# A change to a kernel

A Trainium2 kernel in raw Bass. Each change is traced through the code before it is run; then its result is given, and at the end why.

## The inputs

From the reference program:

~~~python
D_MODEL = 1024
BATCH = 1
SEQ = 256
DEPTH = 2
GRID_W = 64
CTX_LEN = 256
ATTN_HEADS = 4
ATTN_HEAD_DIM = 64
ATTN_V_DIM = 2 * ATTN_HEAD_DIM
ATTN_WIDTH = ATTN_HEADS * ATTN_V_DIM
QK_WIDTH = ATTN_HEADS * 2 * ATTN_HEAD_DIM
POOL_WINDOWS = (2, 4, 8, 16)
POOL_WIDTH = D_MODEL // 4
POOL_GROUP = POOL_WIDTH // len(POOL_WINDOWS)
CONV_WIDTH = D_MODEL // 4
CONV_KERNEL = 31
CONV_PAD = CONV_KERNEL // 2
MIX_WIDTH = ATTN_WIDTH + POOL_WIDTH + CONV_WIDTH
IN_WIDTH = 2 * QK_WIDTH + ATTN_WIDTH + POOL_WIDTH + 2 * CONV_WIDTH
SPLITS = (QK_WIDTH, 2 * QK_WIDTH, 2 * QK_WIDTH + ATTN_WIDTH,
          2 * QK_WIDTH + ATTN_WIDTH + POOL_WIDTH,
          2 * QK_WIDTH + ATTN_WIDTH + POOL_WIDTH + CONV_WIDTH)
FFN_HIDDEN = ((8 * D_MODEL + 3 * 256 - 1) // (3 * 256)) * 256
ROPE_THETA = 10000.0
EPS = 1e-6
BLOCK_Q = 128
HEAD_DIM = 64
MLA_HEADS = D_MODEL // 2 // HEAD_DIM
MLA_NOPE = 64
MLA_ROPE = 32
MLA_QK = MLA_NOPE + MLA_ROPE
MLA_V = HEAD_DIM
Q_BLOCK = 128
def setup_inputs(seed=0):
    out = dict(first_inputs(seed))
    for name, value in second_inputs(seed + 1).items():
        if name != "x":
            out[name + "_2"] = value
    return out
def setup_inputs(seed=0):
    import zlib
    import numpy as np
    out = dict(_drawn_inputs(seed))
    spreads = {}
    factors = {'norm1_g': 6.968,
     'q_norm_g': 8.0,
     'k_norm_g': 8.0,
     'lambda_q1': 4.4,
     'lambda_k1': 7.047,
     'subln_g': 7.154,
     'pool_scale': 8.0,
     'conv_dw_b': 8.0,
     'conv_ln_g': 8.0,
     'conv_ln_b': 8.0,
     'norm2_g': 5.604,
     'attn_norm_2': 6.51,
     'g_cq_2': 8.0,
     'g_ckv_2': 8.0,
     'g_mla_q_2': 8.0,
     'g_mla_k_2': 8.0,
     'g_dil_q_2': 8.0,
     'g_dil_k_2': 8.0,
     'ffn_norm_2': 2.938,
     'conv_b_2': 6.028,
     'lambda_q2': 8.0}
    for name, (base, spread) in spreads.items():
        noise = np.random.default_rng([zlib.crc32(name.encode()), seed]).standard_normal(out[name].shape)
        drawn = base * np.exp(spread * noise) if base else spread * noise
        out[name] = __import__('jax').numpy.asarray(drawn.astype(out[name].dtype))
    for name, factor in factors.items():
        out[name] = (out[name] * factor).astype(out[name].dtype)
    return out
~~~

## The kernel

This version passes the check below. Parts that the changes do not touch are left out, as marked.

~~~python
import math
from contextlib import ExitStack
import numpy as np
import concourse.bass as bass
from concourse import mybir
F32 = mybir.dt.float32
F32R = mybir.dt.float32r
I32 = mybir.dt.int32
ACT = mybir.ActivationFunctionType
ALU = mybir.AluOpType
AXX = mybir.AxisListType.X
P = 128
T = 256
# ... lines 14 to 55 left out
def shape_constants():
    c = {}
    c["ident"] = np.eye(P)
    c["ones"] = np.ones((P, P))
    bo = np.zeros((P, P))
# ... lines 61 to 84 stand in the diff
        hi = np.clip(t + w - w // 2, 0, T)
        rc[64 * (g % 2):64 * (g % 2) + 64, g // 2, :] = 1.0 / (hi - lo)
    b1 = np.concatenate([cs, sn, rc.reshape(P, 2 * T)], axis=1)
    rel = np.arange(512) - 255
    n = np.abs(rel)
    large = 8 + (np.log(np.maximum(n, 1).astype(np.float32) / np.float32(8))
# ... lines 91 to 104 left out
        self.t, self.free = t, []
# ... lines 106 to 108 left out
    def get(self):
        assert self.avail, "no buffer is free"
        return self.avail.pop(0)
    def give(self, b, *freed_by):
        b.free = list(freed_by)
        self.avail.append(b)
def flat(events):
    out = []
    for e in events:
        if isinstance(e, (list, tuple)):
            out += flat(e)
        elif e is not None:
            out.append(e)
    return out
# ... lines 123 to 126 left out
class Memory:
    def __init__(self, nc, banks):
        VT, NV = vec_table()
        cur = [-(-nc.sbuf_base // 32) * 32]
        def sb(name, shape, dt=F32):
            n = int(np.prod(shape[1:])) * 4
            off = cur[0]
            cur[0] += -(-n // 32) * 32
            return nc.alloc_sbuf_tensor_at(name, shape, dt, offset=off)
# ... lines 136 to 146 left out
        self.banks = banks
# ... lines 148 to 154 left out
        self.raw = [sb(f"raw{i}", [P, SLOT]) for i in range(NRAW)]
        self.wh, self.wl, self.st = [], [], []
        for i in range(2 * NSPLIT):
            align(0)
            w, name = ((self.wh, "wh"), (self.wl, "wl"))[i % 2]
            w.append(sb(f"{name}{i // 2}", [P, SLOT], F32R))
# ... lines 161 to 167 stand in the diff
        self.amod = sb("amod", [P, 2, 2, 16])
        self.csil = sb("csil", [P, 8, 32])
        self.sub2 = sb("sub2", [P, 2])
        self.nlam = sb("nlam", [P, 2])
        self.qs = sb("qs", [P, 16])
        self.tmp = [sb(f"tmp{i}", [P, 512]) for i in range(8)]
        align(0)
# ... lines 175 to 182 stand in the diff
        self.qT1 = {s: ra(f"q1{s}", [P, 4, T]) for s in "xc"}
        self.kT1 = ra("k1", [P, 4, 512])
# ... lines 185 to 198 left out
        self.cosx, self.sinx, self.rcnt = self.rope1[:, 0, :], self.rope1[:, 1, :], self.rope1[:, 2:4, :]
# ... lines 200 to 209 left out
        self.q2 = r2("q2", [96, 8, T])
# ... lines 211 to 215 left out
        self.krr = r2("krr", [96, T])
# ... lines 217 to 221 left out
        self.ropeC, self.ropeS = rx("ropeC", [96, T]), rx("ropeS", [96, T])
# ... lines 223 to 225 left out
IN_FIRST = ("m G", "", "G m", "m G", "G", "G h", "m x t", "m", "c m m", "m h", "S m h N s m", "A m m", "m",
            "s m t T h m Z Y t O h h", "h O s m m", "O m", "O m", "", "m", "m")
IN_SECOND = ("K P s s", "m P", "K S m", "x", "N h m h A m", "Z P s s", "m h m", "", "t O m", "", "m O", "")
# ... lines 229 to 234 stand in the diff
        self.order, self.record, self.count = [], [], {}
        self.banks, self.tmps, self.stats = Bufs(M.banks), Bufs(M.tmp), Bufs(M.st)
# ... lines 237 to 242 left out
        self.info, self.before = {}, {}
    def ev(self, sem, by=1):
        self.count[sem] = self.count.get(sem, 0) + by
        return Ev(sem, self.count[sem])
    def step(self, name, **data):
        self.order.append((name, {k: as_now(v) for k, v in data.items()}))
# ... lines 249 to 365 left out
def plan_program(M, pieces):
    p = Plan(M, pieces)
    ev, step, banks, tmps, stats, take = p.ev, p.step, p.banks, p.tmps, p.stats, p.take
# ... lines 369 to 371 left out
        for _ in range(min(n, len(bg))):
            bg.pop(0)()
    class Norm:
# ... lines 375 to 377 left out
        def add(self, pair, ready, single=False):
# ... lines 379 to 441 left out
        def apply(self, upto):
            first = len(self.toks)
            us, t_us = [], []
# ... lines 445 to 466 left out
    t_b1, t_pw, t_lam = ev("ld_b1", 16), ev("ld_poolw", 16), ev("ld_lam", 16)
    for n, dst, src, t in ((2, M.xT["c"][:, :, :], "ctxT", t_x["c"]), (8, M.xT["x"][:, :, :], "xT", t_x["x"]),
# ... lines 469 to 471 left out
        p.before.setdefault(n, []).append(
            lambda dst=dst, src=src, t=t: step("load", dst=dst, src=src, t=t))
# ... lines 474 to 489 left out
    def mod_end(l, cb, m, t_m):
        b2 = banks.get()
        t, t_s = ev("mm"), [ev("modT") for _ in range(4 if cb in (0, 2) else 2)]
# ... lines 493 to 502 left out
        for _ in range(n):
# ... lines 504 to 509 left out
    pp_free = []
    kv_free, q_free, pc_free, aT_free, e_free = [], {"x": [], "c": []}, {"x": [], "c": []}, [], [[t_cs], []]
# ... lines 512 to 542 stand in the diff
        return rest
    pending = []
    def run_pending():
# ... lines 546 to 569 left out
    def project1(l, s, part, b, tk):
# ... lines 571 to 596 left out
        elif part == "p":
            t_p, ts = ev("ppad"), [ev("pool") for _ in range(12)]
            step("pool", s=s, b=b, tk=tk, pad_free=ppad_free[s], t_p=t_p, ab_free=list(pp_free),
                 out_free=[pc_free[s], region_free], ts=ts)
# ... lines 601 to 611 left out
        elif part[0] in "qk":
            i = int(part[1])
            if part[0] == "q":
                out, ow = M.qT1[s][:, 2 * i:2 * i + 2, :], [q_free[s], region_free]
# ... lines 616 to 622 stand in the diff
        else:
            i = int(part[1])
            t0 = 0 if s == "c" else 2
            t = ev("vcopy")
            step("vcopy", dst=M.v1[:, t0:t0 + 2, 256 * i:256 * i + 256], b=b, tk=tk, free=flat([kv_free, region_free]),
# ... lines 628 to 630 left out
    def conv_post(l, s):
        m = banks.get()
        t, t_d = ev("mm"), [ev("cdev"), ev("cdev")]
        sq = tmps.get()
# ... lines 635 to 637 left out
        def two():
            v, rs = banks.get(), tmps.get()
            t2, t_ln, t_rs, t_n = ev("mm"), ev("ln"), ev("rs"), ev("cdev")
# ... lines 641 to 652 left out
    def attention1(l, streams):
# ... lines 654 to 685 left out
        def turned(u):
# ... lines 687 to 695 left out
        def values(g):
            s, h, _ = units[2 * g]
            nk, kparts, dst, mix_toks = nk_of[s], kparts_of[s], streams[s], mix_of[s]
# ... lines 699 to 704 left out
            def norm():
                n, rs = banks.get(), tmps.get()
                t2, t_ln, t_rs, t_y = ev("mm"), ev("ln"), ev("rs"), ev("subln")
# ... lines 708 to 768 left out
        bk, seen = {}, set()
# ... lines 770 to 791 left out
    def ffn_down(name, l, s, hid_toks, gate, gate_tok, ready, with_norm, store=None, unscaled=None):
# ... lines 793 to 850 left out
        t_p, t_s, t_e, t_l = ev("lam"), ev("lam"), ev("lamexp"), [ev("lam") for _ in range(6)]
# ... lines 852 to 870 left out
        for _ in gen:
# ... lines 872 to 968 left out
    t_bias, t_rope, small = [], [], {}
# ... lines 970 to 975 left out
    def tables():
        bb, angb, kb = banks.get(), tmps.get(), tmps.get()
        t, t_l = ev("mm"), ev("tab")
        t_d = [ev("tab") for _ in range(18)]
# ... lines 980 to 1009 left out
    def store(ch, ts):
# ... lines 1011 to 1015 left out
    E2, pT2, qs_free = Bufs(M.E2), [Buf(t) for t in M.pT2], []
    s = "x"
    for l in range(2):
        a = H["x"]
        piece1, t2, t_s, toks = n.first_piece(("in2", l, 1), H["c"], M.V(("an", l)), None, a, hfree["x"], [t, t_vec])
        hfree["c"] = [t2]
        rf = list(region_free)
        dil = {}
        def dil_piece(j):
            if j < 4:
# ... lines 1026 to 1032 stand in the diff
                pending.append(fin)
            else:
                b, tk = p.gemm_tok(("in2", l, 3 + j), a, toks)
                x = ev("vcopy")
                step("vcopy", dst=M.vd[:, :, 256 * (j - 4):256 * (j - 4) + 256], b=b, tk=tk, free=rf, t=x)
# ... lines 1038 to 1040 left out
        lo, cq_toks, ck_toks, krr, kq_use, kq = {1: (piece1, t_s)}, [], [], [], [], []
# ... lines 1042 to 1044 left out
        def lora_last():
            f = take(("in2", l, 2))
            bc = banks.get()
            lo[2] = bc, p.gemm(f, 8, 160, [(0, P, 0, bc), (64, 96, T, bc)], a, toks)
            return lo[2][1]
        def lora_norm():
# ... lines 1051 to 1064 stand in the diff
                rq, rk = tmps.get(), tmps.get()
                r_free = (rq.free, rk.free)
                t_ln, t_rs = [ev("ln"), ev("ln")], [ev("rs"), ev("rs")]
                banks.give(nq, t_ln[0])
                banks.give(nkv, t_ln[1])
                us, t_us, c_toks = [], [], []
                for c in range(5):
# ... lines 1072 to 1075 left out
                    tmps.give(u, *c_toks[c])
                    if c == 1:
                        banks.give(ba, t_us[1])
                    if c == 2:
                        tmps.give(rq, t_us[2])
                    if c == 3:
# ... lines 1082 to 1095 stand in the diff
            pending.append(rest)
        q_toks, k_toks, v_toks, qs_toks = [], [], [], []
        uq = []
        def queries(j):
# ... lines 1100 to 1104 left out
            rest = latent_norm(j, b, tk)
            pending.append(lambda: q_toks.append(rest()))
        def latent_norm(u, b, tok):
            sq, xg = tmps.get(), tmps.get()
            t_sq, t_xg = ev("hsq"), ev("hxg")
# ... lines 1110 to 1125 stand in the diff
            return rest
        def mla_values(f):
            for j in range(2):
                b = banks.get()
                t, x = ev("mm"), ev("vcopy")
                step("mla_v", f=f, j=j, b=b, free=b.free, ck_toks=ck_toks, t=t, x=x, rf=rf)
                banks.give(b, x)
                v_toks.append(x)
        def k_part(hp, f):
# ... lines 1135 to 1137 left out
            def rest():
                nb, r = banks.get(), tmps.get()
                tn, t_l, t_r, o1, o2 = ev("mm"), ev("ln"), ev("rs"), ev("k2"), ev("k2")
# ... lines 1141 to 1153 left out
        def heads():
# ... lines 1155 to 1180 left out
            def turned(h):
# ... lines 1182 to 1212 left out
        bk, ukv = [], []
# ... lines 1214 to 1259 left out
        up0, t2, t_s, toks = nrm.first_piece(("up2", l, 0), tail, M.V(("fn", l)), None, H["x"], hfree["x"], [t])
# ... lines 1261 to 1292 left out
    def wait_ge(self, *events):
        for e in flat(events):
            if self.seen.get(e.sem, 0) < e.val:
                self.eng.wait_ge(self.sems[e.sem], e.val)
                self.seen[e.sem] = e.val
    def inc(self, event, by=1):
        self.done[event.sem] = self.done.get(event.sem, 0) + by
        assert self.done[event.sem] == event.val, event.sem
        return self.sems[event.sem], by
def walk(plan, parts):
    for name, data in plan.order:
        if name in parts:
            parts[name](**data)
def tensor_program(pe, on, M, plan):
# ... lines 1307 to 1343 left out
    def mm(out, lhsT, rhs, start, stop):
        return pe.matmul(out, lhsT, rhs, start=start, stop=stop, skip_group_check=True)
    def init(t_cst, **_):
# ... lines 1347 to 1364 left out
    def modend(m, t_m, b, free, t, **_):
        on.wait_ge(t_m, free)
# ... lines 1367 to 1385 stand in the diff
            ins = mm(b.t[:, j * T:j * T + T], M.poolw[:, 2 * l + j, :], M.pc[s][:, j, :], j == 0, True)
        ins.then_inc(*on.inc(t))
    def conv1(s, m, m_free, ready, t, **_):
        on.wait_ge(ready, m_free)
        for j in range(2):
            ins = mm(m.t[:, 0:T], M.ones, M.pc[s][:, 2 + j, :], j == 0, j == 1)
# ... lines 1392 to 1413 left out
    def sub1(sq, a, n, n_free, t, **_):
        on.wait_ge(a, n_free)
        mm(n.t[:, 0:T], M.ones, sq.t[:, 0:T], True, True).then_inc(*on.inc(t))
# ... lines 1417 to 1423 stand in the diff
        mm(nq.t[:, 0:T], M.ones, s1.t[:, T:2 * T], False, False)
# ... lines 1425 to 1432 stand in the diff
        on.wait_ge(free)
        for k in range(2):
# ... lines 1435 to 1455 left out
    def mla_k2(sq, x, nb, nb_free, tn, **_):
        on.wait_ge(x, nb_free)
        mm(nb.t[0:96, :], M.ones[0:96, 0:96], sq.t[0:96, :], True, True).then_inc(*on.inc(tn))
    def sc2(mla, u, bs, free, ready, ts, **_):
        on.wait_ge(ready, free[0])
        for n in range(4):
            qt, i = (n % 2, n // 2) if mla else (n // 2, n % 2)
            o, sl, p0 = bs[i].t[:, T * qt:T * qt + T], slice(qt * P, qt * P + P), 64 * i
# ... lines 1464 to 1489 left out
def scalar_program(act, on, M, plan, io):
# ... lines 1491 to 1504 left out
    def rsqrt(r, src, n, scale, t_ln, t_rs):
        np_ = src.shape[0]
# ... lines 1507 to 1509 left out
    def init(t_vec, t_cst, t_c, t_cs, z, **_):
# ... lines 1511 to 1530 left out
    def nroot(b, r, r_free, t, t_ln, t_rs, **_):
        on.wait_ge(t, r_free)
# ... lines 1533 to 1549 left out
    def hn1(b, tok, gain, sq, sq_free, xg, xg_free, np_, t_sq, t_xg, **_):
        on.wait_ge(tok, sq_free)
# ... lines 1552 to 1557 stand in the diff
    def qn2(u, s, out_free, t_s, t_ln, t_rs, **_):
        on.wait_ge(t_s, out_free)
        c = M.qs[:, 4 * u:4 * u + 4]
        fn(c, s.t[:, 0:4], ACT.Ln, bias=M.vcol("eps96")).then_inc(*on.inc(t_ln))
        on.wait_ge(t_ln)
        fn(c, c, ACT.Exp, scale=-0.5).then_inc(*on.inc(t_rs))
    def sig(b, tk, sg, free, t, **_):
# ... lines 1565 to 1569 left out
    def poolproj(l, s, b, t, t_x, **_):
# ... lines 1571 to 1574 left out
    def vcopy(dst, b, tk, free, t, **_):
        on.wait_ge(tk, free)
        fn(dst, b.t[:, :].rearrange("p (a c) -> p a c", a=2), ACT.Copy).then_inc(*on.inc(t))
    def conv1(s, sq, sq_free, t_d, a, **_):
        on.wait_ge(t_d, sq_free)
        fn(sq.t[:, :], M.pc[s][:, 2:4, :].rearrange("p a t -> p (a t)"), ACT.Square).then_inc(*on.inc(a))
    def conv2(v, rs, rs_free, t, t_ln, t_rs, **_):
        on.wait_ge(t, rs_free)
# ... lines 1583 to 1597 left out
    def val1(o, sq, sq_free, t, a, **_):
        on.wait_ge(t, sq_free)
        fn(sq.t[:, 0:T], o.t[:, 0:T], ACT.Square).then_inc(*on.inc(a))
    def sub1(h, n, rs, rs_free, dst, split_to, split_free, t, t_ln, t_rs, t_y, p_, **_):
        on.wait_ge(t, rs_free)
        rsqrt(rs, n.t[:, 0:T], T, 1.0 / 128, t_ln, t_rs)
        if p_:
            on.wait_ge(t_y, split_free)
            fn(split_to[0][:, h, :], dst, ACT.Copy).then_inc(*on.inc(p_[0]))
# ... lines 1607 to 1615 left out
    def hidsplit(i, y, ready, free, t, **_):
# ... lines 1617 to 1619 left out
    def lambdas(lsum, t_s, t_e, **_):
        on.wait_ge(t_s)
        fn(lsum.t[:, 4:8], lsum.t[:, 0:4], ACT.Exp).then_inc(*on.inc(t_e))
    def tables(t_d, t_sin, **_):
# ... lines 1624 to 1630 stand in the diff
        kr = bk[2].t[64:96, T:2 * T]
        for i in range(2):
            on.wait_ge(kq_free[i])
            fn(kq[i].t[64:96, :].rearrange("p (a t) -> p a t", a=2), kr.unsqueeze(1).to_broadcast([32, 2, T]),
               ACT.Square).then_inc(*on.inc(k_sq[i]))
        on.wait_ge(xg_free)
        fn(xg.t[64:96, 0:T], kr, ACT.Copy, scale=M.vcol(("gmk", l), 0, 64, 96)).then_inc(*on.inc(k_g))
    def lora2(nq, nkv, tq, tkv, rq, rk, r_free, t_ln, t_rs, us, t_us, c_toks, rf, **_):
        on.wait_ge(tq, r_free[0])
        rsqrt(rq, nq.t[:, 0:T], T, 1.0 / 384, t_ln[0], t_rs[0])
        on.wait_ge(tkv, r_free[1])
        rsqrt(rk, nkv.t[:, 0:T], T, 1.0 / 256, t_ln[1], t_rs[1])
        on.wait_ge(rf)
        for c in range(5):
            dst = M.cqn[0][:, c, :] if c < 3 else M.ckn[0][:, c - 3, :]
            on.wait_ge(t_us[c])
            fn(dst, us[c][0].t[:, 0:T], ACT.Copy).then_inc(*on.inc(c_toks[c][0]))
    def mla_v(j, b, t, x, rf, **_):
        on.wait_ge(t, rf)
        fn(M.v2[:, j, :], b.t[:, :], ACT.Copy).then_inc(*on.inc(x))
    def mla_k1(b, sq, sq_free, t, x, **_):
        on.wait_ge(t, sq_free)
        fn(sq.t[0:64, :], b.t[0:64, :], ACT.Square).then_inc(*on.inc(x))
    def mla_k2(nb, r, r_free, tn, t_l, t_r, **_):
        on.wait_ge(tn, r_free)
        rsqrt(r, nb.t[0:96, :], 512, 1.0 / 96, t_l, t_r)
    def exp2(mla, h, b, d, E, e_free, t_m, t_e, **_):
        src = b.t if mla else E.t
# ... lines 1659 to 1675 left out
    def gate2(i, yg, tg, yu, sg, m, free, t, **_):
        on.wait_ge(tg)
        fn(yg.t[:, :], yg.t[:, :], ACT.Silu).then_inc(*on.inc(sg))
        on.wait_ge(m, free)
# ... lines 1680 to 1686 stand in the diff
                "lora1": lora1, "lora2": lora2, "mla_v": mla_v, "mla_k1": mla_k1, "mla_k2": mla_k2,
                "exp2": exp2, "turn2": turn2, "val2": val2, "tconv": tconv, "gate2": gate2})
def vector_program(dve, on, M, plan):
    tt = dve.tensor_tensor
    def ts(out, a, s1, op0, s2=None, op1=None):
        if s2 is None:
# ... lines 1693 to 1696 left out
    def init(t_vec, **_):
# ... lines 1698 to 1702 left out
    def nfin(s, rs, t_rs, first, us, t_us, toks, gain, shift, out, free, ready, **_):
        on.wait_ge(t_rs, ready)
        for i in range(len(us) + 1):
            c = first + i
            if i < len(us):
                on.wait_ge(us[i][1])
                stt(us[i][0].t[:, 0:T], M.xT[s][:, c, :], gain[:, c:c + 1], rs.t[:, 0:T], ALU.mult,
                    ALU.mult).then_inc(*on.inc(t_us[i]))
# ... lines 1711 to 1724 left out
    def scaled(b, tk, rs, t_rs, t):
        on.wait_ge(tk, t_rs)
        o = b.t[:, :].rearrange("p (a t) -> p a t", t=T)
        tt(o, o, rs.t[:, 0:T].unsqueeze(1).to_broadcast([P, 2, T]), ALU.mult).then_inc(*on.inc(t))
    def nadd(fold, q, acc, t, ready, sums):
        A, B = acc.t[:, 0:T], acc.t[:, T:2 * T]
        on.wait_ge(ready, t[0])
        tt(acc.t[:, :], acc.t[:, :], q.t[:, :], ALU.add).then_inc(*on.inc(sums[0]))
        if fold:
            on.wait_ge(sums[0])
            tt(A, A, B, ALU.add).then_inc(*on.inc(sums[1]))
    def modend(l, cb, b, t, t_s, **_):
        v = b.t[:, :].rearrange("p (i j r) -> p j i r", i=4, j=4)
        on.wait_ge(t)
        for s in range(2):
            o = M.modT[:, l, s, 16 * cb:16 * cb + 16].rearrange("p (j i) -> p j i", j=4)
            bm = M.V(("bmod", l))[:, 16 * cb:16 * cb + 16].rearrange("p (j i) -> p j i", j=4)
            tt(o, v[:, :, :, s], bm, ALU.add).then_inc(*on.inc(t_s[s]))
        if cb in (0, 2):
            g, at8 = (("n1g", l), 8) if cb == 0 else (("n2g", l), 32)
            on.wait_ge(t_s[1])
# ... lines 1746 to 1774 stand in the diff
           sg.t[:, :].rearrange("p (a t) -> p a t", a=2), ALU.mult).then_inc(*on.inc(t))
    def tap(l, s, k, j, ready, free, t, **_):
        src, y = M.upad[s][:, j, k:k + T], M.pc[s][:, 2 + j, :]
        wk = M.V(("cdw", l))[:, 31 * j + k:31 * j + k + 1]
        on.wait_ge(ready)
        if k == 0:
            on.wait_ge(free)
            ts(y, src, wk, ALU.mult, M.vcol(("cdb", l), j), ALU.add).then_inc(*on.inc(t))
        else:
            stt(y, src, wk, y, ALU.mult, ALU.add).then_inc(*on.inc(t))
    def conv1(s, m, ready, t, t_d, **_):
        on.wait_ge(t, ready)
        for j in range(2):
            y = M.pc[s][:, 2 + j, :]
            stt(y, m.t[:, 0:T], -1.0 / 256, y, ALU.mult, ALU.add).then_inc(*on.inc(t_d[j]))
    def conv2(s, rs, a, t_rs, t_n, **_):
        y = M.pc[s][:, 2:4, :]
        on.wait_ge(t_rs, a)
        tt(y, y, rs.t[:, 0:T].unsqueeze(1).to_broadcast([P, 2, T]), ALU.mult).then_inc(*on.inc(t_n))
# ... lines 1794 to 1833 left out
    def lambdas(lsum, free, t_lam, t_p, t_s, t_e, t_l, **_):
# ... lines 1835 to 1840 left out
        for l in range(2):
# ... lines 1842 to 1847 left out
            ts(M.sub2[:, l:l + 1], M.V(("subln", l)), 1.0 - li, ALU.mult).then_inc(*on.inc(t_l[3 * l + 2]))
    def tables(b, angb, kb, a_free, b1_free, lc, rb, t_lc, t_ps, t, t_l, t_d, t_sin, **_):
        on.wait_ge(t, t_lc)
        tt(lc.t[:, :], b.t[:, :], lc.t[:, :], ALU.add).then_inc(*on.inc(t_l))
# ... lines 1852 to 1854 left out
        ang, kk = angb.t[0:96, 0:T], kb.t[0:96, 0:T]
        on.wait_ge(t_ps, a_free)
        dve.tensor_copy(ang, rb.t[0:96, 256:512].bitcast(I32)).then_inc(*on.inc(t_d[0]))
        on.wait_ge(t_d[0])
        ts(ang, ang, M.vcol("ifreq", 0, 0, 96), ALU.mult).then_inc(*on.inc(t_d[1]))
        on.wait_ge(t_d[1], b1_free)
        for i, (dst, quarter) in enumerate(((M.ropeS, 0.0), (M.ropeC, 0.25))):
            d = t_d[2 + 8 * i:10 + 8 * i]
            ts(kk, ang, 1.0 / (2 * math.pi), ALU.mult, quarter, ALU.add).then_inc(*on.inc(d[0]))
            on.wait_ge(d[0])
            ts(kk, kk, MAGIC, ALU.add).then_inc(*on.inc(d[1]))
            on.wait_ge(d[1])
            ts(kk, kk, -MAGIC, ALU.add).then_inc(*on.inc(d[2]))
            on.wait_ge(d[2])
            stt(dst[:, :], kk, -C1, ang, ALU.mult, ALU.add).then_inc(*on.inc(d[3]))
            on.wait_ge(d[3])
            stt(dst[:, :], kk, -C2h, dst[:, :], ALU.mult, ALU.add).then_inc(*on.inc(d[4]))
            on.wait_ge(d[4])
            stt(dst[:, :], kk, -C3, dst[:, :], ALU.mult, ALU.add).then_inc(*on.inc(d[5]))
            on.wait_ge(d[5])
# ... lines 1875 to 1881 stand in the diff
            q = c < 3
            u = us[c][0].t[:, 0:T]
            on.wait_ge(t_rs[0 if q else 1], us[c][1])
            stt(u, b.t[:, o:o + T], M.vcol(("gcq", l), c) if q else M.vcol(("gckv", l), c - 3),
                (rq if q else rk).t[:, 0:T], ALU.mult, ALU.mult).then_inc(*on.inc(t_us[c]))
# ... lines 1887 to 1897 stand in the diff
        stt(M.k2[0:64, 2 * hp:2 * hp + 2, :], v3(b.t[0:64, :]), M.vcol(("gmk", l), 0, 0, 64), v3(r.t[0:64, :]),
            ALU.mult, ALU.mult).then_inc(*on.inc(o1))
        tt(M.k2[64:96, 2 * hp:2 * hp + 2, :], v3(r.t[64:96, :]), M.krr[64:96, :].unsqueeze(1).to_broadcast([32, 2, T]),
           ALU.mult).then_inc(*on.inc(o2))
    def exp2(mla, h, b, t, d, d_free, E, e_free, t_bias, t_b, t_qs, t_m, **_):
        src = b.t if mla else E.t
        on.wait_ge(t, d_free)
        if not mla:
            on.wait_ge(t_bias, e_free)
            stt(E.t[:, :], b.t[:, :], 0.125, M.bias[:, h, :], ALU.mult, ALU.add).then_inc(*on.inc(t_b))
# ... lines 1908 to 1938 left out
    def gate2(yg, yu, tu, sg, m, **_):
# ... lines 1940 to 1946 left out
def gpsimd_program(pool, on, M, plan, io):
    tt = pool.tensor_tensor
    def init(z, t_pads, **_):
# ... lines 1950 to 1954 left out
    def pools(s, pad_free, t_p, ab_free, out_free, ts, **_):
        pad, pa, pb = M.ppad[s], M.pa, M.pb
        on.wait_ge(t_p, pad_free, ab_free, out_free, Ev("ld_b1", 16))
        tt(pa[:, :, 0:271], pad[:, :, 0:271], pad[:, :, 1:272], ALU.add).then_inc(*on.inc(ts[0]))
        for g, (buf, off) in enumerate(((pa, 7), (pb, 6), (pa, 4), (pb, 0))):
            p0, j = 64 * (g % 2), g // 2
            o = M.pc[s][p0:p0 + 64, j, :]
            on.wait_ge(ts[3 * g])
            tt(o, buf[p0:p0 + 64, j, off:off + T], M.rcnt[p0:p0 + 64, j, :], ALU.mult).then_inc(*on.inc(ts[3 * g + 1]))
            on.wait_ge(ts[3 * g + 1])
            tt(o, o, pad[p0:p0 + 64, j, 8:8 + T], ALU.subtract).then_inc(*on.inc(ts[3 * g + 2]))
            if g < 3:
                src, dst, n, sh = ((pa, pb, 269, 2), (pb, pa, 265, 4), (pa, pb, 257, 8))[g]
                on.wait_ge(ts[3 * g + 2])
                tt(dst[:, :, 0:n], src[:, :, 0:n], src[:, :, sh:sh + n], ALU.add).then_inc(*on.inc(ts[3 * g + 3]))
    def hidsplit(i, y, free, t, **_):
        hi, lo = (h[:, 2 * i:2 * i + 2, :].rearrange("p a t -> p (a t)") for h in M.hid)
        on.wait_ge(t[0], free)
        tt(lo, y.t[:, :], hi.bitcast(F32), ALU.subtract).then_inc(*on.inc(t[1]))
    def gate2(i, yu, t, free, **_):
# ... lines 1975 to 1990 stand in the diff
        sp.dma_start(M.raw[r][:, 0:ne], io["wts"][row, :, 0:ne]).then_inc(*on.inc(t, 16))
    def load(dst, src, t):
        sp.dma_start(dst, io[src]).then_inc(*on.inc(t, 16))
    def tab_in(free, oh, lc, rb, t_oh, t_lc, t_rb, t_ps):
# ... lines 1995 to 1998 left out
        sp.dma_start(rb.t[0:96, 256:512].bitcast(I32), io["pos"].to_broadcast([96, T])).then_inc(*on.inc(t_ps, 16))
    def bias_out(i, lc, ready, t):
        on.wait_ge(ready)
        src = lc.t[:, :].unsqueeze(1).to_broadcast([P, 2, 512])
        sp.dma_start(io["tscr"][:, 2 * i:2 * i + 2, :], src).then_inc(*on.inc(t, 16))
    def bias_in(i, free, t):
        on.wait_ge(free)
        h, qt = i // 2 * 4, i % 2
        src = bass.AP(io["tscr"].tensor, h * 512 * P + 255 - P * qt, [[511, P], [512 * P, 4], [1, T]])
        sp.dma_start(M.bias[:, h:h + 4, qt * T:qt * T + T], src).then_inc(*on.inc(t, 16))
    def store(blocks, ready, t):
# ... lines 2010 to 2017 left out
def build(nc, io):
    with ExitStack() as ctx:
        M = Memory(nc, [ctx.enter_context(nc.psum_tensor(f"bank{i}", [P, 512], F32)) for i in range(8)])
        plan = plan_program(M, plan_program(M, None).record)
        sems = {k: ctx.enter_context(nc.semaphore("s_" + k)) for k in plan.count}
# ... lines 2023 to 2046 left out
        row, n, step = PT[key]
# ... lines 2048 to 2080 left out
def _vectors(i):
# ... lines 2082 to 2088 left out
    for l in range(2):
# ... lines 2090 to 2105 left out
        put(("gdq", l), np.tile(i["g_dil_q_2"][l], 2)[:, None])
        put(("gdk", l), np.tile(i["g_dil_k_2"][l], 2)[:, None])
        put(("fn", l), col(i["ffn_norm_2"][l]))
        put(("cw", l), i["conv_w_2"][l].reshape(3, 44, P).transpose(2, 0, 1).reshape(P, 132))
        put(("cb", l), col(i["conv_b_2"][l]))
    put("eps", np.full((P, 1), EPS, np.float32))
# ... lines 2112 to 2118 stand in the diff
def kernel(**inputs):
    import concourse.bacc as bacc
# ... lines 2121 to 2123 left out
    sq, b1, oh, lc = shape_constants()
    pw = np.zeros((P, 4, P), np.float32)
    for l in range(2):
        for g in range(4):
            p0 = 64 * (g % 2)
# ... lines 2129 to 2147 left out
    for k, a in arrays.items():
        io[k] = nc.dram_tensor("in_" + k, a.shape, mybir.dt.from_np(a.dtype), kind="ExternalInput").ap()
    io["tscr"] = nc.dram_tensor("tscr", (P, 8, 512), F32, kind="Internal").ap()
    io["out"] = nc.dram_tensor("out_x", (P, 8, T), F32, kind="ExternalOutput").ap()
# ... lines 2152 to 2155 left out
~~~

## The check

Each version is built for the chip and then run in the instruction-level simulator with its race detector on. The run must end, and the outputs must be finite and agree with the reference within bounds. A version can fail by a data race, a semaphore race, a deadlock, NaN or inf, wrong values, a read of memory that it has not written, or a refusal by the build. The simulator fills memory that was never written with NaN and refuses most reads of bytes that still belong to an earlier tile.

## Change 1, to the kernel above

~~~diff
--- before.py
+++ after.py
@@ -61,24 +61,14 @@
     bo[:64, :64] = 1
     bo[64:, 64:] = 1
     c["bones"] = bo
-    j1 = np.zeros((P, P))
-    for i in range(64):
-        j1[2 * i + 1, 2 * i] = -1
-        j1[2 * i, 2 * i + 1] = 1
-    c["swap1"] = j1
-    j2 = np.zeros((P, P))
-    for i in range(16):
-        j2[80 + i, 64 + i] = -1
-        j2[64 + i, 80 + i] = 1
-    c["swap2"] = j2
-    sq = np.concatenate([c[k] for k in ("ident", "ones", "bones", "swap1", "swap2")], axis=1)
+    sq = np.concatenate([c[k] for k in ("ident", "ones", "bones")], axis=1)
     t = np.arange(T)
     inv = np.float32(10000.0) ** (-np.arange(0, 32, 2, dtype=np.float32) / np.float32(32))
     row, col = (t // 64).astype(np.float32), (t % 64).astype(np.float32)
     ang = np.concatenate([row[:, None] * inv, col[:, None] * inv], axis=1).astype(np.float32)
     dim = (np.arange(P) % 64) // 2
     cs = np.cos(ang.astype(np.float64))[:, dim].T
-    sn = np.sin(ang.astype(np.float64))[:, dim].T
+    sn = np.sin(ang.astype(np.float64))[:, dim].T * np.where(np.arange(P) % 2, 1.0, -1.0)[:, None]
     rc = np.zeros((P, 2, T))
     for g, w in enumerate((2, 4, 8, 16)):
         lo = np.clip(t - w // 2, 0, T)
@@ -161,7 +151,7 @@
             if i < 4:
                 self.st += [sb(f"st{2 * i + j}", [P, 8]) for j in range(2)]
         vec = sb("vec", [P, NV])
-        cst = sb("cst", [P, 5 * P])
+        cst = sb("cst", [P, 3 * P])
         self.vec, self.cst = vec, cst
         mod_off = cur[0]
         self.modT = sb("modT", [P, 2, 2, 48])
@@ -175,8 +165,8 @@
         reg_off = cur[0]
         cur[0] += FT * T * 8
         b1_off = cur[0]
-        self.ident, self.ones, self.bones, self.swap1, self.swap2 = (
-            cst[:, P * i:P * i + P] for i in range(5))
+        self.ident, self.ones, self.bones = (
+            cst[:, P * i:P * i + P] for i in range(3))
         self.V = lambda k: vec[:, VT[k][0]:VT[k][0] + VT[k][1]]
         self.vcol = lambda k, i=0, p0=0, p1=P: vec[p0:p1, VT[k][0] + i:VT[k][0] + i + 1]
         ra = area(reg_off)
@@ -229,6 +219,8 @@
 BETWEEN = ("h r D0 h L0 L2 N r r D2 D4 r D3", "", "D1 r r Q0", "K0", "", "s K1 h s V Q1", "r r", "s r D5 h h", "h r",
            "Q3 Q2 h", "", "s K2 r r r K3 h", "s", "r O0 h O1 s", "", "O2", "", "h O3 h", "h", "h s T0 T1 T2 T3 h")
 BY_HALF, BY_COLS = [(1, 0), (1, 1), (0, 0), (0, 1)], [(0, 0), (1, 0), (0, 1), (1, 1)]
+PAIRS = ((slice(0, P, 2), slice(1, P, 2)), (slice(1, P, 2), slice(0, P, 2)))
+HALVES = ((slice(64, 80), slice(80, 96)), (slice(80, 96), slice(64, 80)))
 class Plan:
     def __init__(self, M, pieces):
         self.M, self.pieces = M, pieces
@@ -512,31 +504,34 @@
     hfree = {"x": [], "c": []}
     kv_tok, q_tok = {}, {}
     region_free = []
+    n_turn = [0]
+    def turned_rows(rows, src, dst, ready, free):
+        t = [ev(f"swap{n_turn[0]}", 16) for _ in range(2)]
+        n_turn[0] += 1
+        step("swap", rows=rows, src=src, dst=dst, ready=ready, free=free, t=t)
+        return t[-1]
     def heads_norm(b, tok, gain, nfeat, blk, swap, tables, out, out_free, np_=P):
         sq, xg = tmps.get(), tmps.get()
         t_sq, t_xg = ev("hsq"), ev("hxg")
         step("hn1", b=b, tok=tok, gain=gain, sq=sq, sq_free=sq.free, xg=xg, xg_free=xg.free, np_=np_, t_sq=t_sq,
              t_xg=t_xg)
         banks.give(b, t_xg)
+        if swap:
+            y = tmps.get()
+            t_r = turned_rows(PAIRS, xg.t[:, :], y.t, t_xg, y.free)
         def rest():
             s, t_s = banks.get(), ev("mm")
-            r, t_r = (None, None) if swap is None else (banks.get(), ev("mm"))
-            s_free, r_free = s.free, r and r.free
+            s_free = s.free
             tmps.give(sq, t_s)
             rs, t_ln, t_rs = tmps.get(), ev("ln"), ev("rs")
             rs_free = rs.free
             banks.give(s, t_ln)
-            if swap is None:
-                y, y_free, t_d = None, None, [ev("rope")]
-            else:
-                y, t_d = tmps.get(), [ev("rope") for _ in range(4)]
-                y_free = y.free
-                banks.give(r, t_d[0])
-            step("hn2", s=s, s_free=s_free, r=r, r_free=r_free, sq=sq, t_sq=t_sq, xg=xg, t_xg=t_xg, rs=rs,
-                 rs_free=rs_free, y=y, y_free=y_free, blk=blk, swap=swap, tables=tables, nfeat=nfeat, np_=np_,
-                 out=out, out_free=out_free, t_s=t_s, t_r=t_r, t_ln=t_ln, t_rs=t_rs, t_d=t_d)
-            tmps.give(xg, t_d[0] if swap is None else t_d[2])
-            if y:
+            t_d = [ev("rope") for _ in range(4 if swap else 1)]
+            step("hn2", s=s, s_free=s_free, sq=sq, t_sq=t_sq, xg=xg, t_xg=t_xg, rs=rs, rs_free=rs_free,
+                 y=y if swap else None, blk=blk, tables=tables, nfeat=nfeat, np_=np_, out=out, out_free=out_free, t_s=t_s,
+                 t_r=t_r if swap else None, t_ln=t_ln, t_rs=t_rs, t_d=t_d)
+            tmps.give(xg, t_d[2 if swap else 0], t_r if swap else None)
+            if swap:
                 tmps.give(y, t_d[-1])
             tmps.give(rs, t_d[-1])
             return t_d[-1]
@@ -616,7 +611,7 @@
             else:
                 out, ow = M.kT1[:, 2 * i:2 * i + 2, kcol:kcol + T], [kv_free, region_free]
             rest = heads_norm(b, tk, M.V(("qg" if part[0] == "q" else "kg", l)), 64, M.bones,
-                              M.swap1 if s == "x" else None, (M.cosx, M.sinx, t_b1), out, flat(ow))
+                              s == "x", (M.cosx, M.sinx, t_b1), out, flat(ow))
             def fin():
                 (q_tok if part[0] == "q" else kv_tok)[(s, part)] = rest()
             pending.append(fin)
@@ -1026,7 +1021,7 @@
                 b, tk = p.gemm_pair(("in2", l, 3 + j), a, toks)
                 dst = (M.qd, M.qd, M.kd, M.kd)[j]
                 i = j % 2
-                rest = heads_norm(b, tk, M.V(("gdq" if j < 2 else "gdk", l)), 64, M.bones, None, None,
+                rest = heads_norm(b, tk, M.V(("gdq" if j < 2 else "gdk", l)), 64, M.bones, False, None,
                                   dst[:, 2 * i:2 * i + 2, :], rf)
                 def fin():
                     dil[j] = rest()
@@ -1051,14 +1046,15 @@
             (ba, ta), (bb, tb), (bc, tc) = lo[0], lo[1], lo[2]
             sq3, xg = [tmps.get() for _ in range(3)], tmps.get()
             kq.extend(tmps.get() for _ in range(2))
-            a3, k_sq, z, k_g = [ev("lsq") for _ in range(3)], [ev("lsq"), ev("lsq")], ev("zero"), ev("lsq")
+            a3, k_sq, k_g = [ev("lsq") for _ in range(3)], [ev("lsq"), ev("lsq")], ev("lsq")
             step("lora1", l=l, bk=(ba, bb, bc), tk=(ta, tb, tc), sq3=sq3, sq_free=[q.free for q in sq3], xg=xg,
-                 xg_free=xg.free, a3=a3, kq=kq, kq_free=[q.free for q in kq], k_sq=k_sq, z=z, k_g=k_g)
+                 xg_free=xg.free, a3=a3, kq=kq, kq_free=[q.free for q in kq], k_sq=k_sq, k_g=k_g)
+            t_sw = turned_rows(HALVES, xg.t[:, 0:T], xg.t[:, T:2 * T], k_g, [])
             kq_use.extend([t] for t in k_sq)
             def rest():
-                nq, nkv, br, rq, rk = banks.get(), banks.get(), banks.get(), None, None
-                tq, tkv, t_sw = ev("mm"), ev("mm"), ev("mm")
-                bfree = flat([nq.free, nkv.free, br.free])
+                nq, nkv, rq, rk = banks.get(), banks.get(), None, None
+                tq, tkv = ev("mm"), ev("mm")
+                bfree = flat([nq.free, nkv.free])
                 tmps.give(sq3[0], tq)
                 tmps.give(sq3[1], tkv)
                 tmps.give(sq3[2], tkv)
@@ -1082,14 +1078,11 @@
                         banks.give(bb, t_us[3])
                 tmps.give(rk, t_us[4])
                 banks.give(bc, t_us[4])
-                y1 = tmps.get()
                 t_kr = [ev("kr") for _ in range(3)]
-                step("lora2", l=l, bk=(ba, bb, bc), sq3=sq3, a3=a3, xg=xg, z=z, k_g=k_g, nq=nq, nkv=nkv, br=br, bfree=bfree,
+                step("lora2", l=l, bk=(ba, bb, bc), sq3=sq3, a3=a3, xg=xg, k_g=k_g, nq=nq, nkv=nkv, bfree=bfree,
                      tq=tq, tkv=tkv, t_sw=t_sw, rq=rq, rk=rk, r_free=r_free, t_ln=t_ln, t_rs=t_rs, us=us, t_us=t_us,
-                     c_toks=c_toks, y1=y1, y1_free=y1.free, t_rope=list(t_rope), t_kr=t_kr, rf=rf)
-                banks.give(br, t_kr[0])
-                tmps.give(y1, t_kr[2])
-                tmps.give(xg, t_kr[1], t_sw)
+                     c_toks=c_toks, t_rope=list(t_rope), t_kr=t_kr, rf=rf)
+                tmps.give(xg, t_kr[2])
                 cq_toks.extend(c_toks[0:3])
                 ck_toks.extend(c_toks[3:5])
                 krr.append(t_kr[2])
@@ -1110,16 +1103,16 @@
             step("hn1", b=b, tok=tok, gain=M.vcol(("gmq", l), 0, 0, 96), sq=sq, sq_free=sq.free, xg=xg,
                  xg_free=xg.free, np_=96, t_sq=t_sq, t_xg=t_xg)
             banks.give(b, t_xg)
+            y = tmps.get()
+            t_r = turned_rows(HALVES, xg.t[:, :], y.t, t_xg, y.free)
             def rest():
-                s_, r, y = banks.get(), banks.get(), tmps.get()
-                t_s, t_r, t_ln, t_rs, t_d = ev("mm"), ev("mm"), ev("ln"), ev("rs"), [ev("rope") for _ in range(3)]
-                step("qn2", u=u, s=s_, s_free=s_.free, r=r, r_free=r.free, sq=sq, t_sq=t_sq, xg=xg, t_xg=t_xg, y=y,
-                     y_free=y.free, t_tab=list(t_rope), out_free=flat([rf, qs_free]), t_s=t_s, t_r=t_r, t_ln=t_ln,
-                     t_rs=t_rs, t_d=t_d)
+                s_ = banks.get()
+                t_s, t_ln, t_rs, t_d = ev("mm"), ev("ln"), ev("rs"), [ev("rope") for _ in range(3)]
+                step("qn2", u=u, s=s_, s_free=s_.free, sq=sq, t_sq=t_sq, xg=xg, t_xg=t_xg, y=y, t_tab=list(t_rope),
+                     out_free=flat([rf, qs_free]), t_s=t_s, t_r=t_r, t_ln=t_ln, t_rs=t_rs, t_d=t_d)
                 tmps.give(sq, t_s)
                 banks.give(s_, t_ln)
-                banks.give(r, t_d[0])
-                tmps.give(xg, t_d[2])
+                tmps.give(xg, t_d[1], t_r)
                 tmps.give(y, t_d[2])
                 qs_toks.append(t_rs)
                 return t_d[2]
@@ -1367,19 +1360,14 @@
         for i in range(4):
             ins = pe.transpose(b.t[:, P * i:P * i + P], m.t[:, P * i:P * i + P], M.ident)
         ins.then_inc(*on.inc(t))
-    def hn2(s, s_free, r, r_free, sq, t_sq, xg, t_xg, blk, swap, np_, t_s, t_r, **_):
+    def hn2(s, s_free, sq, t_sq, blk, np_, t_s, **_):
         on.wait_ge(t_sq, s_free)
         mm(s.t[0:np_, :], blk, sq.t[0:np_, :], True, True).then_inc(*on.inc(t_s))
-        if swap is not None:
-            on.wait_ge(t_xg, r_free)
-            mm(r.t[0:np_, :], swap, xg.t[0:np_, :], True, True).then_inc(*on.inc(t_r))
-    def qn2(s, s_free, r, r_free, sq, t_sq, xg, t_xg, t_s, t_r, **_):
+    def qn2(s, s_free, sq, t_sq, t_s, **_):
         on.wait_ge(t_sq, s_free)
         for j in range(4):
             ins = mm(s.t[:, j:j + 1], sq.t[0:96, P * j:P * j + P], M.ones[0:96, 0:1], j == 0, True)
         ins.then_inc(*on.inc(t_s))
-        on.wait_ge(t_xg, r_free)
-        mm(r.t[0:96, :], M.swap2[0:96, 0:96], xg.t[0:96, :], True, True).then_inc(*on.inc(t_r))
     def poolproj(l, s, b, free, ready, t, t_pw=None, **_):
         on.wait_ge(ready, free, Ev("ld_poolw", 16))
         for j in range(2):
@@ -1417,7 +1405,7 @@
     def tables(b, free, oh, rb, t_oh, t_rb, t, **_):
         on.wait_ge(t_oh, t_rb, free)
         mm(b.t[:, :], rb.t[0:32, 0:P], oh.t[0:32, :], True, True).then_inc(*on.inc(t))
-    def lora2(sq3, a3, xg, z, k_g, nq, nkv, br, bfree, tq, tkv, t_sw, **_):
+    def lora2(sq3, a3, nq, nkv, bfree, tq, tkv, **_):
         s1, s2, s3 = sq3
         on.wait_ge(bfree, a3)
         mm(nq.t[:, 0:T], M.ones, s1.t[:, 0:T], True, False)
@@ -1425,8 +1413,6 @@
         mm(nq.t[:, 0:T], M.ones, s2.t[:, 0:T], False, True).then_inc(*on.inc(tq))
         mm(nkv.t[:, 0:T], M.ones, s2.t[:, T:2 * T], True, False)
         mm(nkv.t[:, 0:T], M.ones, s3.t[:, 0:T], False, True).then_inc(*on.inc(tkv))
-        on.wait_ge(z, k_g)
-        mm(br.t[0:96, 0:T], M.swap2[0:96, 0:96], xg.t[0:96, 0:T], True, True).then_inc(*on.inc(t_sw))
     def mla_v(f, j, b, free, ck_toks, t, **_):
         o = b.t[:, :].rearrange("p (h c) -> p h c", h=8)
         sl = slice(P * j, P * j + P)
@@ -1552,6 +1538,10 @@
         fn(sq.t[0:np_, :], b.t[0:np_, :], ACT.Square).then_inc(*on.inc(t_sq))
         on.wait_ge(xg_free)
         fn(xg.t[0:np_, :], b.t[0:np_, :], ACT.Copy, scale=gain).then_inc(*on.inc(t_xg))
+    def swap(rows, src, dst, ready, free, t):
+        on.wait_ge(ready, free)
+        for (to, frm), t_i in zip(rows, t):
+            act.dma_start(dst[to, :], src[frm, :]).then_inc(*on.inc(t_i, 16))
     def hn2(s, rs, rs_free, nfeat, np_, t_s, t_ln, t_rs, **_):
         on.wait_ge(t_s, rs_free)
         rsqrt(rs, s.t[0:np_, :], 512, 1.0 / nfeat, t_ln, t_rs)
@@ -1624,7 +1614,7 @@
         for i, dst in enumerate((M.ropeS, M.ropeC)):
             on.wait_ge(t_d[9 + 8 * i])
             fn(dst[:, :], dst[:, :], ACT.Sin).then_inc(*on.inc(t_sin[i]))
-    def lora1(l, bk, tk, sq3, sq_free, xg, xg_free, a3, kq, kq_free, k_sq, z, k_g, **_):
+    def lora1(l, bk, tk, sq3, sq_free, xg, xg_free, a3, kq, kq_free, k_sq, k_g, **_):
         for i, n in enumerate((512, 512, T)):
             on.wait_ge(tk[i], sq_free[i])
             fn(sq3[i].t[:, 0:n], bk[i].t[:, 0:n], ACT.Square).then_inc(*on.inc(a3[i]))
@@ -1680,7 +1670,7 @@
         o = M.hid[0][:, 2 * i:2 * i + 2, :].rearrange("p a t -> p (a t)")
         fn(o, yu.t[:, :], ACT.Copy).then_inc(*on.inc(t[0]))
     walk(plan, {"init": init, "split": split, "nsq": nsq, "nroot": nroot, "nraw": nraw, "nfin": nfin, "modc": modc, "hn1": hn1,
-                "hn2": hn2, "qn2": qn2, "sig": sig, "pool": pool, "poolproj": poolproj, "vcopy": vcopy, "conv1": conv1,
+                "swap": swap, "hn2": hn2, "qn2": qn2, "sig": sig, "pool": pool, "poolproj": poolproj, "vcopy": vcopy, "conv1": conv1,
                 "conv2": conv2, "conv3": conv3, "log_set": log_set, "exp1": exp1, "turn1": turn1, "val1": val1,
                 "sub1": sub1, "pcsplit": pcsplit,
                 "stsplit": stsplit, "silu": silu, "hidsplit": hidsplit, "lambdas": lambdas, "tables": tables,
@@ -1746,29 +1736,31 @@
             for s in range(2):
                 stt(M.amod[:, l, s, 4 * cb:4 * cb + 8], M.modT[:, l, s, at8:at8 + 8], 1.0, M.V(g), ALU.add,
                     ALU.mult).then_inc(*on.inc(t_s[2 + s]))
-    def hn2(r, xg, t_xg, rs, y, y_free, tables, np_, out, out_free, t_r, t_rs, t_d, **_):
+    def hn2(xg, t_xg, rs, y, tables, np_, out, out_free, t_r, t_rs, t_d, **_):
         v = lambda x: x[0:np_, :].rearrange("p (a t) -> p a t", a=2)
-        if r is None:
+        if y is None:
             on.wait_ge(t_xg, t_rs, out_free)
             tt(out, v(xg.t), v(rs.t), ALU.mult).then_inc(*on.inc(t_d[0]))
             return
         C, S, t_tab = tables
         wide = lambda x: x[0:np_, :].unsqueeze(1).to_broadcast([np_, 2, T])
-        on.wait_ge(t_r, t_tab, y_free)
-        tt(v(y.t), v(r.t), wide(S), ALU.mult).then_inc(*on.inc(t_d[0]))
+        on.wait_ge(t_r, t_tab)
+        tt(v(y.t), v(y.t), wide(S), ALU.mult).then_inc(*on.inc(t_d[0]))
         tt(v(xg.t), v(xg.t), wide(C), ALU.mult).then_inc(*on.inc(t_d[1]))
         on.wait_ge(t_d[1])
         tt(v(y.t), v(y.t), v(xg.t), ALU.add).then_inc(*on.inc(t_d[2]))
         on.wait_ge(t_d[2], t_rs, out_free)
         tt(out, v(y.t), v(rs.t), ALU.mult).then_inc(*on.inc(t_d[3]))
-    def qn2(u, r, xg, t_xg, y, y_free, t_tab, out_free, t_r, t_d, **_):
-        v = lambda x: x[0:96, :].rearrange("p (a t) -> p a t", a=2)
-        wide = lambda x: x[0:96, :].unsqueeze(1).to_broadcast([96, 2, T])
-        on.wait_ge(t_r, t_tab, y_free)
-        tt(v(y.t), v(r.t), wide(M.ropeS), ALU.mult).then_inc(*on.inc(t_d[0]))
-        tt(v(xg.t), v(xg.t), wide(M.ropeC), ALU.mult).then_inc(*on.inc(t_d[1]))
-        on.wait_ge(t_d[1], out_free)
-        tt(M.q2[:, 2 * u:2 * u + 2, :], v(y.t), v(xg.t), ALU.add).then_inc(*on.inc(t_d[2]))
+    def qn2(u, xg, t_xg, y, t_tab, out_free, t_r, t_d, **_):
+        v = lambda x, p0=0: x[p0:96, :].rearrange("p (a t) -> p a t", a=2)
+        wide = lambda x, p0=0: x[p0:96, :].unsqueeze(1).to_broadcast([96 - p0, 2, T])
+        o = M.q2[:, 2 * u:2 * u + 2, :]
+        on.wait_ge(t_xg, t_tab, out_free)
+        tt(o, v(xg.t), wide(M.ropeC), ALU.mult).then_inc(*on.inc(t_d[0]))
+        on.wait_ge(t_r)
+        tt(v(y.t, 64), v(y.t, 64), wide(M.ropeS, 64), ALU.mult).then_inc(*on.inc(t_d[1]))
+        on.wait_ge(t_d[1])
+        tt(o[64:96, :, :], o[64:96, :, :], v(y.t, 64), ALU.add).then_inc(*on.inc(t_d[2]))
     def glu(s, b, tk, sg, t_sg, free, t, **_):
         on.wait_ge(tk, t_sg, free)
         tt(M.upad[s][:, :, 15:15 + T], b.t[:, :].rearrange("p (a t) -> p a t", a=2),
@@ -1875,7 +1867,7 @@
             ts(dst[:, :], dst[:, :], quarter * 2 * math.pi, ALU.add, 3.1415925, ALU.min).then_inc(*on.inc(d[6]))
             on.wait_ge(d[6])
             ts(dst[:, :], dst[:, :], -3.1415925, ALU.max).then_inc(*on.inc(d[7]))
-    def lora2(l, bk, a3, k_g, rq, rk, t_rs, us, t_us, c_toks, xg, br, t_sw, t_rope, y1, y1_free, t_kr, rf, **_):
+    def lora2(l, bk, a3, k_g, rq, rk, t_rs, us, t_us, c_toks, xg, t_sw, t_rope, t_kr, rf, **_):
         ba, bb, bc = bk
         on.wait_ge(a3, k_g, rf)
         for c, (b, o) in enumerate(((ba, 0), (ba, T), (bb, 0), (bb, T), (bc, 0))):
@@ -1887,11 +1879,12 @@
             hi, lo = ((M.cqn if q else M.ckn)[n][:, c if q else c - 3, :] for n in range(2))
             on.wait_ge(t_us[c], c_toks[c][0])
             tt(lo, u, hi.bitcast(F32), ALU.subtract).then_inc(*on.inc(c_toks[c][1]))
-        on.wait_ge(t_sw, t_rope, y1_free)
-        tt(y1.t[64:96, 0:T], br.t[64:96, 0:T], M.ropeS[64:96, :], ALU.mult).then_inc(*on.inc(t_kr[0]))
+        on.wait_ge(t_sw, t_rope)
+        turned = xg.t[64:96, T:2 * T]
+        tt(turned, turned, M.ropeS[64:96, :], ALU.mult).then_inc(*on.inc(t_kr[0]))
         tt(M.krr[64:96, :], xg.t[64:96, 0:T], M.ropeC[64:96, :], ALU.mult).then_inc(*on.inc(t_kr[1]))
         on.wait_ge(t_kr[1])
-        tt(M.krr[64:96, :], M.krr[64:96, :], y1.t[64:96, 0:T], ALU.add).then_inc(*on.inc(t_kr[2]))
+        tt(M.krr[64:96, :], M.krr[64:96, :], turned, ALU.add).then_inc(*on.inc(t_kr[2]))
     def mla_k2(l, hp, b, r, t_krr, t_r, o1, o2, rf, **_):
         v3 = lambda x: x.rearrange("p (a t) -> p a t", a=2)
         on.wait_ge(t_r, rf, t_krr)
@@ -1975,16 +1968,12 @@
         hi, lo = (h[:, 2 * i:2 * i + 2, :].rearrange("p a t -> p (a t)") for h in M.hid)
         on.wait_ge(t[0], free)
         tt(lo, yu.t[:, :], hi.bitcast(F32), ALU.subtract).then_inc(*on.inc(t[1]))
-    def lora1(xg, xg_free, z, **_):
-        on.wait_ge(xg_free)
-        pool.memset(xg.t[0:64, 0:T], 0.0).then_inc(*on.inc(z))
     def store(blocks, ready, t):
         c, e = blocks
         if e < 8:
             on.wait_ge(ready)
             pool.dma_start(io["out"][:, c:e, :], M.xT["x"][:, c:e, :]).then_inc(*on.inc(t, 16))
-    walk(plan, {"init": init, "pool": pools, "hidsplit": hidsplit, "gate2": gate2, "lora1": lora1,
-                "store": store})
+    walk(plan, {"init": init, "pool": pools, "hidsplit": hidsplit, "gate2": gate2, "store": store})
 def sync_program(sp, on, M, plan, io):
     def piece(r, row, ne, free, t):
         on.wait_ge(free)
@@ -2112,7 +2101,7 @@
     put("eps96", np.full((P, 1), 96 * EPS, np.float32))
     fr = np.zeros((P, 1), np.float32)
     inv = np.float32(10000.0) ** (-np.arange(16, dtype=np.float32) / np.float32(16))
-    fr[64:80, 0] = inv
+    fr[64:80, 0] = -inv
     fr[80:96, 0] = inv
     put("ifreq", fr)
     return out
~~~

### Trace

1. The hunks in order.
 - Constants: the swap matrices leave `sq`, and `sn` gets a sign of -1 on even partitions.
 - `cst` shrinks from 5P to 3P, with three views instead of five.
 - `PAIRS` and `HALVES` give (to, from) partition slices.
 - `turned_rows` plans a "swap" step with semaphore `swap{n}`, two events of 16. `heads_norm` takes `y` early and loses bank `r`.
 - Two call sites pass a boolean.
 - `lora_norm` drops event `z`, bank `br` and `y1`; the right half of `xg` receives turned rows.
 - `latent_norm` takes `y` early and drops bank `r`.
 - TensorE loses three swap matmuls. ScalarE gains `swap`, two DMAs. VectorE `hn2`, `qn2` and `lora2` read `y` or `xg` instead of PSUM. GpSimd loses its memset.
 - `fr[64:80]` is negated.

2. Sign of the first rotation. Old matmul: `j1[2i+1, 2i] = -1`, so out[2i] = -x[2i+1] and out[2i+1] = x[2i]. New: `PAIRS[0]` writes rows 0, 2, ..., 126 from rows 1, 3, ..., 127, and `PAIRS[1]` does the opposite. `np.where(np.arange(P) % 2, 1.0, -1.0)` is -1 on rows 0, 2, ..., 126. Row 0 gets -sin·x[1], row 1 sin·x[0], row 127 sin·x[126]. These equal the old values, since `dim` is shared within a pair.

3. Sign of the second rotation. Old: out[64+i] = -x[80+i], out[80+i] = x[64+i]. `HALVES` copies 80:96 to 64:80 and back. With frequency -inv on 64:80, the sine turns negative and the cosine stays, so the product matches. Rows 0:64 have frequency 0, so `ropeC` is 1 and `ropeS` is 0. Does range reduction hold for a negative angle? The code adds `MAGIC`, subtracts it, then removes multiples through `C1`, `C2h`, `C3`. That is symmetric if `MAGIC` is of the 1.5·2^23 kind; with a bare 2^23, negative values would round to halves. The value of `MAGIC` is left out, so this stays a small open risk.

4. Semaphores of `swap`. Each call makes a new name, with events 16 and 32. `act.dma_start(...).then_inc(*on.inc(t_i, 16))` runs the assert at 16, then 32. Consumers get `t[-1]`, value 32. The Trainium skill's DMA page warns that with two DMAs on one semaphore an intermediate count does not say which one has landed. Nothing waits for 16; 32 needs every increment of both. The name is never reused, so no third increment can meet the wait. Number of names: first block x stream, q0 q1 k0 k1, over 2 layers gives 8; second block, one lora and four query groups over 2 layers, gives 10. Eighteen is a small addition to the 256 on the core, of which some are reserved, although the other names cannot all be counted.

5. Legality of the DMAs. Source and destination are SBUF on the ScalarE queue, with no cast and no transpose. Dim 0 carries the partition step of 2 and the last dim is contiguous: 64 rows of 512 fp32, or 16 rows of 512 or 256. The DMA page takes the partition from dim 0, which is where the step stands. The step-one rule on the SBUF page is for compute engines and does not reach these DMAs.

6. `heads_norm` ordering. `hn1` writes `xg` with `t_xg`; `swap` does `on.wait_ge(ready, free)` with `t_xg` and `y.free` before issuing, so issue order alone is not relied on. VectorE waits `t_r`, then multiplies `y` in place and overwrites `xg` in place. Could the overwrite race with the DMA's read of `xg`? No: `on.wait_ge(t_r, t_tab)` precedes both, and 32 means both DMAs are done. The sum waits `t_d[1]`, and because "rope" is counted in order on VectorE that value covers `t_d[0]`. `xg` is released at `t_d[2]` and `t_r`, `y` at `t_d[3]`. In the false case `give` gets a None, which `flat` drops.

7. `qn2`. The first op writes all 96 rows of `o` from `xg` and `ropeC` after `t_xg, t_tab, out_free`; the DMA only reads `xg` at that time, so there are two readers. The second op waits `t_r` and touches `y[64:96]`, just the rows the DMA wrote; rows 0:64 of `y` are never read. The third reads `o[64:96]` from the first op: `wait_ge(t_d[1])` implies `t_d[0]`, so this same-engine read has its wait. Both inputs start at partition 64 in each of the last two ops, the same quadrant. Releases: `xg` at `t_d[1]` and `t_r`, `y` at `t_d[2]`.

8. `lora2`. Destination `xg.t[:, T:2T]` has `free=[]`. Who orders it after the buffer's former user? ScalarE itself ran `on.wait_ge(xg_free)` before writing `k_g`, and `swap` follows on that queue after waiting `k_g`. Source columns 0:T and destination columns T:2T are disjoint. VectorE waits `t_sw`, turns rows 64:96, writes `krr`, waits `t_kr[1]`, adds. `xg` is given back at `t_kr[2]`, after all of it. The removed memset served only the matmul's rows 0:64, which no one reads now; its wait on `z` left with it.

9. Event order. `lsq` is incremented as three `a3`, two `k_sq`, one `k_g`, the order of allocation. "mm" loses one event per removed matmul with its increment. "rope" keeps its numbers and order in `qn2`, and `t_kr` in `lora2`.

10. Deadlock. ScalarE now blocks on `y.free` right after `hn1`. Those events belong to steps planned earlier, since `y` was returned before this `get`, and engines walk the plan in order. The wait points only backwards.

11. Does `Bufs.get` still find a buffer among 8 `tmp`? `latent_norm` now holds 3 while pending, before 2. Reading `r` in `BETWEEN` as one pending item run (the counts of D, N, Q, K against r fit this): after N, two `kq` stay out. Q0 gives 5, K0 and K1 use `kq`, Q1 gives 8. Then `r r` runs Q0, back to 5, and K0's `r` takes one briefly. Later Q3 and Q2 give 2 + 3 + 3 = 8, and their rests need no further tmp. At N itself, D0's two and six are 8, as before, since D passes False. Eight fits exactly if the "h" and "s" items hold none; those lines, and the first block's interleaving, are left out. `lora_norm` needs one less, and banks get looser everywhere.

12. Leftover uses. All printed references to `M.swap1`, `M.swap2`, `br`, `y1` and `z` of lora are gone; `cst` and `sq` agree at 3P columns.

13. Forecast: no fault is established. The riskiest access is the in-place overwrite of `xg` in `hn2` against the swap DMA, closed by `on.wait_ge(t_r, t_tab)` at 32. The remaining risks are the exactly full `tmps` pool, which would be a build assert, and the unseen `MAGIC`. A pass is expected.

Verdict before the run: it passes the check (chance of passing: 77 in 100).

### Result

The version passed the check. It also gave the right result on a Trainium2 chip.

## Why change 1 passed

A near version failed with a semaphore race:

~~~text
SemaphoreRace: DVE (I-18408) waits for semaphore $135 s_swap0 >= 16, which can be met by Activation (I-15427) (incremented it to 16) and also by Activation (I-15428) (incremented it to 32): on hardware the wait may pass after either.
~~~

From that version to this one:

~~~diff
--- before.py
+++ after.py
@@ -510,5 +510,5 @@
         n_turn[0] += 1
         step("swap", rows=rows, src=src, dst=dst, ready=ready, free=free, t=t)
-        return t
+        return t[-1]
     def heads_norm(b, tok, gain, nfeat, blk, swap, tables, out, out_free, np_=P):
         sq, xg = tmps.get(), tmps.get()
~~~

The easiest place to break was the completion of the two DMAs that one swap issues. `swap` runs `act.dma_start(...).then_inc(*on.inc(t_i, 16))` twice on one semaphore and orders neither DMA against the other. The first increment to arrive may therefore come from either.

The near version returned `t`, so the consumer got both events. `wait_ge` flattens them and emits a wait for 16, then one for 32. The message names that first wait: DVE on `s_swap0 >= 16`, which I-15427 or I-15428 can meet. The wait is likely the one in `hn2`, `on.wait_ge(t_r, t_tab)`, since `swap0` is the first call planned.

`return t[-1]` leaves only the wait for 32. That needs every increment of both DMAs, and the name from `n_turn` is never reused, so no third increment exists. The rule is in the message, and the DMA page of the Trainium skill agrees: with two DMAs in flight on one semaphore, an intermediate value does not tell which bytes have landed.

In the near version the wait for 32 still followed, so harm to data on a chip looks unlikely; not run. The same 32 covers the in-place writes of `y` and `xg` in `hn2`.

The trace in hindsight. The forecast was right. Step 4 decided it: "Nothing waits for 16; 32 needs every increment of both", which is the very wait the near version's message rejects. Steps 6 and 8 close the buffer reuse.



Step 3 left the value of `MAGIC` open, and step 11 guessed at how the letters of `BETWEEN` drive the eight temporaries, with the "h" and "s" items left out. The pass settles both as far as the outcome goes: the negative angles reduce within the bounds, and no `get` found the pool empty. It does not confirm the step-by-step counts of step 11.

To carry over. When a matmul is replaced by two DMAs that increment one semaphore, and the second is ordered neither after the first one's increments nor after the wait for them, check that consumers wait only for the full sum, since a wait for the first DMA's share can be met by either.
